# A change to a kernel

A Trainium2 kernel in Tile for eight cores. Each change is traced through the code before it is run; then its result is given, and at the end why.

## The inputs

From the reference program:

~~~python
D_MODEL = 1024
BATCH = 1
SEQ = 256
DEPTH = 1
CTX_LEN = 256
GRID_W = 64
F_GROUPS = 4
F_GROUP_DIM = 128
F_DIM = F_GROUPS * F_GROUP_DIM
NQK_HEADS = 4
NV_HEADS = 8
DK = 128
DV = 128
QK_DIM = NQK_HEADS * DK
V_DIM = NV_HEADS * DV
QKV_DIM = 2 * QK_DIM + V_DIM
CONV_K = 3
CHUNK = 64
BETA_OFF = QKV_DIM
A_OFF = BETA_OFF + 2 * NV_HEADS
GDN_IN_COLS = A_OFF + 2 * NV_HEADS
Z_OFF = GDN_IN_COLS
F_OFF = Z_OFF + V_DIM
GA_OFF = F_OFF + F_DIM
GB_OFF = GA_OFF + D_MODEL
IN_COLS = GB_OFF + D_MODEL
N_EXPERTS = 32
TOP_K = 4
D_EXPERT = D_MODEL
SWIGLU_ALPHA = 1.702
SWIGLU_LIMIT = 7.0
MOE_BLOCK = 128
EPS = 1e-6
kernel_name = 'hybrid_fnet_gdn_moe_dit_block'
_drawn_inputs = setup_float32
def setup_float32(seed: int = 0) -> dict:
    key = jax.random.key(0)
    ks = jax.random.split(key, 32)
    D = D_MODEL
    nrm = lambda k, shape, s: jax.random.normal(k, shape, jnp.float32) * s
    dt = jnp.exp(jax.random.uniform(ks[11], (DEPTH, 2, NV_HEADS), jnp.float32, math.log(1e-3), math.log(1e-1)))
    return {
        'x': nrm(ks[0], (BATCH, SEQ, D), 1.0),
        'c': nrm(ks[1], (BATCH, D), 1.0),
        'ctx': nrm(ks[2], (BATCH, CTX_LEN, D), 1.0),
        'c_ctx': nrm(ks[3], (D,), 1.0),
        'w_mod': nrm(ks[4], (DEPTH, D, 6 * D), 0.5 * D ** -0.5),
        'b_mod': nrm(ks[5], (DEPTH, 6 * D), 0.02),
        'norm1_g': 1.0 + nrm(ks[6], (DEPTH, D), 0.05),
        'norm2_g': 1.0 + nrm(ks[7], (DEPTH, D), 0.05),
        'w_in': nrm(ks[8], (DEPTH, D, IN_COLS), D ** -0.5),
        'conv_w': nrm(ks[9], (DEPTH, CONV_K, CONV_K, QKV_DIM), 1.0 / CONV_K),
        'a_log': jnp.log(jax.random.uniform(ks[10], (DEPTH, 2, NV_HEADS), jnp.float32, 1.0, 16.0)),
        'dt_bias': dt + jnp.log(-jnp.expm1(-dt)),
        'gdn_norm_g': 1.0 + nrm(ks[12], (DEPTH, DV), 0.05),
        'w_fourier_out': nrm(ks[13], (DEPTH, F_DIM, D), F_DIM ** -0.5),
        'w_gdn_out': nrm(ks[14], (DEPTH, V_DIM, D), V_DIM ** -0.5),
        'w_merge_out': nrm(ks[15], (DEPTH, D, D), D ** -0.5),
        'w_router': nrm(ks[16], (DEPTH, D, N_EXPERTS), D ** -0.5),
        'b_router': nrm(ks[17], (DEPTH, N_EXPERTS), 0.01),
        'w_gate': nrm(ks[18], (DEPTH, N_EXPERTS, D, D_EXPERT), D ** -0.5),
        'b_gate': nrm(ks[19], (DEPTH, N_EXPERTS, D_EXPERT), 0.01),
        'w_up': nrm(ks[20], (DEPTH, N_EXPERTS, D, D_EXPERT), D ** -0.5),
        'b_up': nrm(ks[21], (DEPTH, N_EXPERTS, D_EXPERT), 0.01),
        'w_down': nrm(ks[22], (DEPTH, N_EXPERTS, D_EXPERT, D), D_EXPERT ** -0.5),
        'b_down': nrm(ks[23], (DEPTH, N_EXPERTS, D), 0.01),
        'final_norm_g': 1.0 + nrm(ks[24], (D,), 0.05),
    }
def setup_float32(seed=0):
    import zlib
    import numpy as np
    out = dict(_drawn_inputs(seed))
    spreads = {}
    factors = {'ctx': 4.506,
     'c_ctx': 5.917,
     'norm1_g': 3.125,
     'gdn_norm_g': 6.589,
     'b_router': 40.194,
     'b_gate': 64.0,
     'b_up': 64.0,
     'b_down': 64.0,
     'norm2_g': 6.104}
    for name, (base, spread) in spreads.items():
        noise = np.random.default_rng([zlib.crc32(name.encode()), seed]).standard_normal(out[name].shape)
        drawn = base * np.exp(spread * noise) if base else spread * noise
        out[name] = __import__('jax').numpy.asarray(drawn.astype(out[name].dtype))
    for name, factor in factors.items():
        out[name] = (out[name] * factor).astype(out[name].dtype)
    return out
def setup_inputs():
    return {k: jnp.asarray(v).astype(jnp.bfloat16) for k, v in setup_float32(0).items()}
~~~

## The kernel

This version passes the check below. Parts that the changes do not touch are left out, as marked.

~~~python
import numpy as np
import ml_dtypes
import concourse.bass as bass
import concourse.tile as tile
from concourse import mybir
BF = mybir.dt.bfloat16
F32 = mybir.dt.float32
ACT = mybir.ActivationFunctionType
ALU = mybir.AluOpType
AX = mybir.AxisListType
GROUPS = [list(range(8))]
D = 1024
EPS = 1e-6
CAP = 96
NW = 8
BETA_OFF, A_OFF = 2048, 2064
Z_OFF = 2080
F_OFF = Z_OFF + 1024
GA_OFF = F_OFF + 512
GB_OFF = GA_OFF + 1024
def input_shard_spec():
    c = ("core_a", "core_b", "hbm")
    return {
        "w_gate": (None, c, None, None),
        "w_up": (None, c, None, None),
        "w_down": (None, c, None, None),
        "b_gate": (None, c, None),
        "b_up": (None, c, None),
        "b_down": (None, c, None),
    }
def _consts():
    i = np.arange(128)
    J, I = np.meshgrid(i, i, indexing="ij")
    parts = [np.eye(128), (J <= I), (J >= I), (J < I)]
    for s in range(7):
        b = 1 << s
        same = (J // (2 * b)) == (I // (2 * b))
        low = same & (J // b % 2 == 1) & (I // b % 2 == 0)
        parts.append(-1.0 * low)
        parts.append(-1.0 * low.T)
    a = np.concatenate([np.asarray(p, np.float32) for p in parts], axis=1)
    return a.astype(ml_dtypes.bfloat16)
def _dft():
    n = np.arange(256)
    al = 2 * np.pi * np.outer(n, n) / 256
# ... lines 46 to 55 left out
def kernel(tc, ins, outs):
    nc = tc.nc
    pid = nc.partition_id()
    PE, DVE, SC, GP = nc.tensor, nc.vector, nc.scalar, nc.gpsimd
    sbp = tc.sbuf_pool(name="sb", bufs=1)
    sb = sbp.__enter__()
# ... lines 62 to 64 left out
    NB = {"b": 6, "f": 2}
    def S(shape, dt=BF, name=None, tag=None):
        uid[0] += 1
        if tag is None:
            return sb.tile(shape, dt, name=name or f"t{uid[0]}")
        return sb.tile(shape, dt, tag=tag, bufs=1, name=name or f"t{uid[0]}")
    class View:
        def __init__(self, ap):
            self.ap_ = ap
        def __getitem__(self, k):
            return self.ap_[k]
    def composite(name, shapes, size=8192, tag="wexp", bufs=NW):
        t = sb.tile([128, size], BF, tag=tag, bufs=bufs, name=name)
        out, off = [], 0
        for sh in shapes:
            dt = BF
            if sh[-1] is F32:
                dt, sh = F32, sh[:-1]
            n = int(np.prod(sh)) * (2 if dt is F32 else 1)
            a = t[:, off:off + n]
            if dt is F32:
                a = a.bitcast(F32)
            nm = "abcde"[:len(sh)]
            if len(sh) > 1:
                a = a.rearrange("p (%s) -> p %s" % (" ".join(nm), " ".join(nm)), **dict(zip(nm, sh)))
            out.append(View(a))
            off += n
        assert off <= size, (name, off)
        return out
    def PS(dt=F32, tag="b"):
        uid[0] += 1
        return pp.tile([128, 512 if dt == F32 else 1024], dt, tag=tag, bufs=NB[tag], name=f"p{uid[0]}")
    def dma(out, in_):
        return nc.sync.dma_start(out=out, in_=in_)
    hold = []
    def mm(out, lhsT, rhs, start, stop):
        if hold:
            i_ = PE.matmul(out, lhsT=lhsT, rhs=rhs, start=start, stop=stop)
            j_ = hold.pop()
            if j_.ins.engine != i_.ins.engine:
                after(i_, j_)
            else:
                tc.add_manual_dep(i_.ins, j_.ins.name,
                                  mybir.DependencyInfo(mybir.DependencyClass.NoSync, mybir.DependencyReason.DATA), reason="order")
            return i_
        return PE.matmul(out, lhsT=lhsT, rhs=rhs, start=start, stop=stop)
    def act(out, in_, func, **kw):
        return SC.activation(out, in_, func, **kw)
    def sigm(t):
        act(t, t, ACT.Exp, scale=-1.0)
        act(t, t, ACT.Ln, bias=1.0)
        act(t, t, ACT.Exp, scale=-1.0)
    def gather(dst, src, pat="R p f -> S p R f"):
        with tc.collective(replica_groups=GROUPS, shared_outs=[dst[:]], sems=1) as cc:
            (recv,) = cc.sems
            tr = cc.remote_dma_broadcast_einops(dst[:], src[:], remote_sem=recv, repeat=pat)
            cc.wait_inc(recv, 16, acquire=[dst[:]])
        return tr
    def after(i, j):
        tc.add_manual_dep(i.ins, j.ins.name,
                          mybir.DependencyInfo(mybir.DependencyClass.Sync, mybir.DependencyReason.DATA), reason="order")
    EI = mybir.EngineType
    ms = tc.manual_schedule(engines={EI.Activation})
    ms.__enter__()
    LE, SL = "natural_log_exp_and_others", "silu_and_others"
    fl = "p a b -> p (a b)"
    fl3 = "p a b c -> p (a b c)"
    cst_d = nc.inline_tensor(_consts(), name="cst")
    lt_np, dd_np = _dft()
    lt_d = nc.inline_tensor(lt_np, name="dft_l")
    dd_d = nc.inline_tensor(dd_np, name="dft_d")
    ctx_t, x_t, wm1, junk, junk2 = composite("bigA", [(2, 1024), (2, 1024), (8, 256), (1024,), (1024,)])
    uT, wm2 = composite("bigB", [(8, 512), (8, 512)])
    wk, wv, wq, wz, wf, wga, wgb, dd, dgl = composite("bigC", [(8, 128)] * 7 + [(256,), (6, 128)])
    dg, pc, px, sqk, sqq, sl1 = composite("bigD", [(27, 128), (3, 258), (3, 6, 66), (512,), (256,), (3, 512)])
    uw, ATt, Stt, Xt, Yt, yh, slx = composite(
        "bigH", [(2, 4, 256), (4, 128), (6, 128), (2, 512), (2, 512), (2, 128), (2, 512, F32)])
    xmin, ebc, E2b, rn1, zr, fT, fa = composite(
        "midE", [(2, 512, F32), (2, 256, F32), (2, 4, 128), (512, F32), (2, 128, F32), (256,), (2, 256)], 6400, "midE", 1)
    rn0, kT, qT, kv, U, E2, kED, G = composite(
        "midF", [(256, F32), (512,), (256,), (2, 4, 128), (2, 4, 128), (2, 4, 128), (2, 2, 4, 128), (2, 256)],
        6912, "midF", 1)
    IAt, QK, qE = composite("midG", [(7, 2, 512), (2, 2, 128), (2, 256)], 8192, "midG", 1)
    kE, kD = View(kED[:, 0]), View(kED[:, 1])
    SC.dma_start(out=x_t[:], in_=ins["x"][0].rearrange("(a p) d -> p a d", p=128))
    SC.preload_act_table_set(LE)
    rowE = S([32, 128])
    dma(rowE[0:8, :], ins["c"][0].rearrange("(k p) -> k p", p=128))
    dma(rowE[8:16, :], ins["c_ctx"][:].rearrange("(k p) -> k p", p=128))
    dma(rowE[16:24, :], ins["norm1_g"][0].rearrange("(k p) -> k p", p=128))
    ident = S([128, 128], name="ident")
    cst = S([128, 17, 128], name="cst_sb")
    cdv = cst_d[:, :].rearrange("p (a b) -> p a b", b=128)
    dma(ident[:], cdv[:, 0, :])
    ident = ident[:]
    ustrict = cst[:, 2, :]
    wmod = ins["w_mod"][0].rearrange("(k p) n -> p k n", p=128)
    rowB = S([2, 128])
    dma(rowB[:], ins["b_mod"][0, bass.ds(pid * 256, 256)].rearrange("(j p) -> j p", p=128))
    dma(wm1[:], wmod[:, :, bass.ds(pid * 256, 256)])
    dma(ctx_t[:], ins["ctx"][0].rearrange("(a p) d -> p a d", p=128))
    win = ins["w_in"][0].rearrange("(k p) n -> p k n", p=128)
    def wcols(t, off, n=128):
        return dma(t[:], win[:, :, bass.ds(off, n)])
    qh = pid // 2
    wab32 = S([128, 8, 32])
    dma(wab32[:], win[:, :, BETA_OFF:BETA_OFF + 32])
    cwr = S([27, 128])
    cwd = ins["conv_w"][0].rearrange("a b c -> (a b) c")
    dma(cwr[9:18, :], cwd[:, bass.ds(qh * 128 + 512, 128)])
    dma(cwr[18:27, :], cwd[:, bass.ds(pid * 128 + 1024, 128)])
    dma(cwr[0:9, :], cwd[:, bass.ds(qh * 128, 128)])
    al_sb = S([128, 2, 8])
    dma(al_sb[:], ins["a_log"][0].partition_broadcast(128))
    dtb_sb = S([128, 2, 8])
    dma(dtb_sb[:], ins["dt_bias"][0].partition_broadcast(128))
    wcols(wk, qh * 128 + 512)
    epsc = S([128, 1], F32)
    DVE.memset(epsc[:], EPS)
    qbias = S([128, 1], F32)
    DVE.memset(qbias[:], float(np.log(128.0 ** -0.5)))
    ones_bf = S([128, 128])
    DVE.memset(ones_bf[:], 1.0)
    ones_f = S([128, 128], F32)
    DVE.memset(ones_f[:], 1.0)
    iota = S([128, CAP])
    GP.iota(iota[:], pattern=[[1, CAP]], base=0, channel_multiplier=0, allow_small_or_imprecise_dtypes=True)
    for t_ in (Xt, Yt):
        GP.tensor_copy(t_[:].rearrange("p d (u i) -> p (d u) i", u=4), ident.unsqueeze(1).to_broadcast([128, 8, 128]))
    GP.memset(pc[:], 0.0)
    GP.memset(px[:], 0.0)
    pve = PS(BF)
    PE.transpose(pve[:, 0:24], rowE[0:24, :], ident[0:24, 0:24])
    PE.transpose(pve[:, 32:34], rowB[:], ident[0:2, 0:2])
    vE = S([128, 40], F32)
    DVE.tensor_copy(vE[:, 0:24], pve[:, 0:24])
# ... lines 201 to 203 left out
    sgc = S([128, 16], F32)
    act(sgc[:], vE[:, 0:16], ACT.Exp, scale=-1.0)
    DVE.tensor_scalar(out=sgc[:], in0=sgc[:], scalar1=1.0, scalar2=None, op0=ALU.add)
    DVE.reciprocal(out=sgc[:], in_=sgc[:])
    DVE.tensor_tensor(out=sgc[:], in0=sgc[:], in1=vE[:, 0:16], op=ALU.mult)
# ... lines 209 to 211 left out
    DVE.tensor_tensor(out=sc[:, 1], in0=sgv, in1=sc[:, 0], op=ALU.subtract)
# ... lines 213 to 220 left out
    DVE.tensor_tensor(out=m1[:], in0=mh[:, :, 0:2], in1=mh[:, :, 2:4], op=ALU.add)
# ... lines 222 to 236 left out
    rowL = S([77, 128])
    dma(rowL[0:4, :], ins["b_mod"][0, bass.ds(pid * 512 + 2048, 512)].rearrange("(j p) -> j p", p=128))
    dma(rowL[4:12, :], ins["norm2_g"][0].rearrange("(k p) -> k p", p=128))
    dma(rowL[12:44, :], ins["b_gate"][0].rearrange("e (k p) -> (e k) p", p=128))
    dma(rowL[44:76, :], ins["b_up"][0].rearrange("e (k p) -> (e k) p", p=128))
    dma(rowL[76:77, :], ins["norm2_g"][0:1, bass.ds(pid * 128, 128)])
    gn_sb = S([128, 128])
    dma(gn_sb[:], ins["gdn_norm_g"][0].partition_broadcast(128))
    fgo = S([128, 128])
    dma(fgo[:], ins["final_norm_g"][bass.ds(pid * 128, 128)].partition_broadcast(128))
    wfo = S([128, 4, 128])
    dma(wfo[:], ins["w_fourier_out"][0].rearrange("(k p) n -> p k n", p=128)[:, :, bass.ds(pid * 128, 128)])
    wgo = S([128, 8, 128])
    dma(wgo[:], ins["w_gdn_out"][0].rearrange("(k p) n -> p k n", p=128)[:, :, bass.ds(pid * 128, 128)])
    wmo = S([128, 8, 128])
    dma(wmo[:], ins["w_merge_out"][0].rearrange("(k p) n -> p k n", p=128)[:, :, bass.ds(pid * 128, 128)])
    xs = S([128, 2, 128])
    dma(xs[:], ins["x"][0].rearrange("(a p) d -> p a d", p=128)[:, :, bass.ds(pid * 128, 128)])
    wro = S([128, 32])
    dma(wro[:], ins["w_router"][0, bass.ds(pid * 128, 128), :])
    brb = S([128, 32])
    dma(brb[:], ins["b_router"][0].partition_broadcast(128))
    wtiles = {}
    wdma = []
    def wload(idx):
        e, m = divmod(idx, 3)
        t = sb.tile([128, 8, 1024], BF, tag="wexp", bufs=NW, name=f"wexp{idx}")
        src = ins[("w_gate", "w_up", "w_down")[m]][0, e].rearrange("(k p) n -> p k n", p=128)
        for h in range(8):
            i = nc.sync.dma_start(out=t[:, h, :], in_=src[:, h, :])
            wdma.append(i)
            if len(wdma) > 3:
                after(i, wdma[-4])
        wtiles[idx] = t
    for idx in range(3):
        wload(idx)
    m1v = m1a[:].rearrange("p r (j s) -> p (r j) s", s=2)
    gsc = S([128, 8, 2], F32)
    with tc.high_priority():
        DVE.tensor_scalar(out=gsc[:], in0=m1v[:, 8:16, :], scalar1=1.0, scalar2=None, op0=ALU.add)
        DVE.tensor_tensor(out=gsc[:], in0=gsc[:], in1=g1v.unsqueeze(2).to_broadcast([128, 8, 2]), op=ALU.mult)
    cw = S([128, 32], F32)
    pcw = PS(BF)
    PE.transpose(pcw[:, 0:27], cwr[:], ident[0:27, 0:27])
    DVE.tensor_copy(cw[:, 0:27], pcw[:, 0:27])
    GP.memset(IAt[:], 0.0)
    for t in (1, 2):
        for w in range(9):
            (DVE if t == 1 else GP).tensor_scalar(out=dg[:, 9 * t + w, :], in0=ident, scalar1=cw[:, 9 * t + w:9 * t + w + 1],
                                                      scalar2=None, op0=ALU.mult)
    ss = S([128, 4], F32)
    rs = S([128, 4], F32)
    for st in (1, 0):
        src = x_t if st else ctx_t
        act(junk[:], src[:, 0, :], ACT.Square, accum_out=ss[:, 2 * st:2 * st + 1])
        DVE.scalar_tensor_tensor(out=junk2[:], in0=src[:, 1, :], scalar=1.0, in1=src[:, 1, :], op0=ALU.mult,
                                 op1=ALU.mult, accum_out=ss[:, 2 * st + 1:2 * st + 2])
        act(rs[:, 2 * st:2 * st + 2], ss[:, 2 * st:2 * st + 2], ACT.Ln, scale=1.0 / D, bias=epsc[:])
        act(rs[:, 2 * st:2 * st + 2], rs[:, 2 * st:2 * st + 2], ACT.Exp, scale=-0.5)
        for b in range(2):
            DVE.tensor_scalar(out=dgl[:, 2 * st + b, :], in0=ident, scalar1=rs[:, 2 * st + b:2 * st + b + 1], scalar2=None,
                              op0=ALU.mult)
            if st:
                DVE.scalar_tensor_tensor(out=dgl[:, 4 + b, :], in0=ident, scalar=rs[:, 2 + b:3 + b], in1=dgl[:, 2 + b, :],
                                         op0=ALU.mult, op1=ALU.subtract)
    def warm(n):
        pw = PS(tag="f")
        hold.append(last)
        for _ in range(n):
            mm(pw[:], ident, x_t[:, 0, 0:512], True, True)
    for st in (1, 0):
        src = x_t if st else ctx_t
# ... lines 309 to 338 left out
    silu = {t: sl1[:, t, :] for t in range(3)}
    def conv(t, wt, tag, dep=None):
        pq = PS(tag=tag)
        lo = 256 if t == 0 else 0
# ... lines 343 to 358 left out
    DVE.tensor_scalar(out=beta[:], in0=abs_[:, 0:2, :], scalar1=-40.0, scalar2=None, op0=ALU.max)
    pvk = conv(1, wk, "b")
    ksx = slx[:, 0, :]
    DVE.tensor_scalar(out=ksx, in0=pvk[:], scalar1=-40.0, scalar2=None, op0=ALU.max)
# ... lines 363 to 369 left out
    DVE.tensor_tensor(out=ya_[:], in0=abs_[:, 2:4, :], in1=dt_own[:].unsqueeze(2).to_broadcast([128, 2, 4]), op=ALU.add)
    nab = S([128, 2, 4], F32)
    DVE.scalar_tensor_tensor(out=nab[:], in0=ya_[:], scalar=-1.0, in1=ya_[:], op0=ALU.mult, op1=ALU.min)
# ... lines 373 to 378 left out
    DVE.scalar_tensor_tensor(out=lg[:], in0=ya_[:], scalar=0.0, in1=nab[:], op0=ALU.max, op1=ALU.add)
    DVE.scalar_tensor_tensor(out=lg[:], in0=lg[:], scalar=-1.0, in1=nea[:].unsqueeze(2).to_broadcast([128, 2, 4]),
                             op0=ALU.mult, op1=ALU.mult)
    lgs = S([128, 2, 2, 4])
    DVE.tensor_copy(lgs[:, 0], lg[:])
    DVE.tensor_tensor(out=lgs[:, 1], in0=lg[:], in1=lgs[:, 0], op=ALU.subtract)
# ... lines 385 to 395 left out
    DVE.tensor_tensor(out=ekd[:].rearrange(fl), in0=gcs[:, 8:16], in1=gcs[:, 0:8], op=ALU.subtract)
# ... lines 397 to 412 left out
    DVE.tensor_tensor(out=sqk[:], in0=silu[1], in1=silu[1], op=ALU.mult)
# ... lines 414 to 421 left out
    DVE.tensor_scalar(out=sqs[:, 0:4], in0=pss[:, 0:4], scalar1=EPS, scalar2=None, op0=ALU.add)
    DVE.reciprocal(out=rk2[:], in_=sqs[:, 0:4])
    DVE.tensor_tensor(out=br2[:], in0=beta[:], in1=rk2[:].unsqueeze(1).to_broadcast([128, 2, 4]), op=ALU.mult)
# ... lines 425 to 429 left out
        GP.tensor_tensor(out=E2[:, d_, 2:4], in0=E2[:, d_, 2:4], in1=cst[:, d_, :].unsqueeze(1).to_broadcast([128, 2, 128]), op=ALU.mult)
# ... lines 431 to 445 left out
    gya = S([128, 256], F32)
    def fill0():
        SC.copy(out=kv[:, 0].rearrange(fl), in_=ptk[:, 0:512])
        for d in range(2):
            GP.tensor_tensor(out=kE[:, d], in0=kv[:, 0], in1=eg[:, d, :].unsqueeze(2).to_broadcast([128, 4, 128]), op=ALU.mult)
        pvv = conv(2, wv, "f", silk_i)
        act(silu[2], pvv[:], ACT.Silu)
    def fill1():
        for w in range(9):
            DVE.tensor_scalar(out=dg[:, w, :], in0=ident, scalar1=cw[:, w:w + 1], scalar2=None, op0=ALU.mult)
        pvq = conv(0, wq, "f")
        act(silu[0][:, 256:512], pvq[:, 256:512], ACT.Silu)
        DVE.tensor_tensor(out=sqq[:], in0=silu[0][:, 256:512], in1=silu[0][:, 256:512], op=ALU.mult)
        pt = PS(BF, tag="f")
        for b in range(4):
            PE.transpose(pt[:, 128 * b:128 * b + 128], silu[2][:, 128 * b:128 * b + 128], ident)
        DVE.tensor_copy(kv[:, 1].rearrange(fl), pt[:, 0:512])
    def fill2():
        pz = PS(tag="f")
        for b in range(2):
            for k in range(8):
                mm(pz[:, 128 * b:128 * b + 128], uT[:, k, 256 + 128 * b:384 + 128 * b], wz[:, k, :], k == 0, k == 7)
        act(zr[:], pz[:, 0:256].rearrange("p (b c) -> p b c", b=2), ACT.Silu)
        GP.tensor_tensor(out=zg[:], in0=zr[:], in1=gn_sb[:].unsqueeze(1).to_broadcast([128, 2, 128]), op=ALU.mult)
        for d in range(2):
            GP.tensor_tensor(out=qE[:, d, :], in0=silu[0][:, 256:512], in1=ebc[:, d, :], op=ALU.mult)
    def fill3():
        pg_ = PS(tag="f")
        for i_, wt in enumerate((wga, wgb)):
# ... lines 475 to 477 left out
        GP.tensor_scalar(out=gab[:], in0=gab[:], scalar1=0.5, scalar2=0.5, op0=ALU.mult, op1=ALU.add)
# ... lines 479 to 481 left out
        DVE.tensor_scalar(out=bu1[:].rearrange(fl), in0=vL[:, 44:76], scalar1=1.0, scalar2=None, op0=ALU.add)
# ... lines 483 to 488 left out
        DVE.tensor_tensor(out=m2[:], in0=mh2[:, :, 0], in1=mh2[:, :, 1], op=ALU.add)
        DVE.tensor_tensor(out=m2[:], in0=m2[:], in1=vL[:, 0:4], op=ALU.add)
        gather(m2a, m2)
    def fill4():
        SC.preload_act_table_set(LE)
        psq = PS(tag="f")
        for b in range(2):
            mm(psq[:, b:b + 1], sqq[:, 128 * b:128 * b + 128], ones_bf[:, 0:1], True, True)
        DVE.tensor_scalar(out=sqs[:, 4:6], in0=psq[:, 0:2], scalar1=EPS, scalar2=None, op0=ALU.add)
# ... lines 498 to 502 left out
        DVE.tensor_tensor(out=ekd[:], in0=ekd[:], in1=rkb, op=ALU.mult)
        DVE.tensor_tensor(out=bro[:], in0=beta[:], in1=rkb, op=ALU.mult)
        GP.tensor_tensor(out=kv[:, 1], in0=kv[:, 1], in1=rinv[:].unsqueeze(2).to_broadcast([128, 4, 128]), op=ALU.mult)
# ... lines 506 to 511 left out
        for d in range(2):
            for b in range(2):
                DVE.scalar_tensor_tensor(out=QK[:, d, b], in0=pqk[:, 128 * b:128 * b + 128], scalar=rr[:, 2 + b:3 + b],
                                         in1=E2[:, d, 2 + b], op0=ALU.mult, op1=ALU.mult)
    def fill5():
        pf = PS(tag="f")
        for k in range(8):
# ... lines 519 to 532 left out
    fills = [fill0, fill1, fill2, fill3, fill4, fill5]
    def half(ap, b, t):
        return ap.rearrange("p (n t b) -> p n t b", t=2, b=b)[:, :, t, :]
    for s in range(7):
        B = 1 << s
        M = [IAt[:, s, d_, :] for d_ in range(2)]
# ... lines 539 to 548 left out
        for d_ in range(2):
            pY[d_] = PS()
            mm(pY[d_][:, 0:256], ident, half(Yt[:, d_, :], B, 1 - d_), True, False)
            for u in range(4):
                us = slice(128 * u, 128 * u + 128)
                mm(pY[d_][:, 64 * u:64 * u + 64], M[d_][:, us], half(Yt[:, d_, us], B, 1 - d_), False, u == 3)
            if s < 6:
                pX[d_] = PS()
                mm(pX[d_][:, 0:256], ident, half(Xt[:, d_, :], B, d_), True, False)
                for u in range(4):
                    us = slice(128 * u, 128 * u + 128)
                    mm(pX[d_][:, 64 * u:64 * u + 64], Yt[:, d_, us], half(M[d_][:, us], B, d_), False, u == 3)
        for d_ in range(2):
            if s < 6:
                o = half(Xt[:, d_, :], B, d_)
                i_ = pX[d_][:, 0:256].rearrange("p (n b) -> p n b", b=B)
                DVE.tensor_copy(o, i_) if d_ else SC.copy(out=o, in_=i_)
            o = half(Yt[:, d_, :], B, 1 - d_)
            i_ = pY[d_][:, 0:256].rearrange("p (n b) -> p n b", b=B)
            SC.copy(out=o, in_=i_) if d_ else DVE.tensor_copy(o, i_)
        if s < len(fills):
            with tc.high_priority(offset=-200):
                fills[s]()
    g2v = vL[:, 4:12]
    bgf = vL[:, 12:44].rearrange("p (e k) -> p e k", e=4)
    g2o = vL[:, 76:77]
    for idx in range(3, 8):
        wload(idx)
    with tc.high_priority(offset=-600):
        pya = PS(tag="f")
        for g in range(4):
            mm(pya[:, 0:256], wfo[:, g, :], ffa[:, 2 * g:2 * g + 2, :].rearrange(fl), g == 0, g == 3)
        DVE.tensor_tensor(out=gya[:], in0=gab[:, 0, :], in1=pya[:, 0:256], op=ALU.mult)
    for d_ in range(2):
        for h in range(2):
            pu = PS()
            for bb in range(2):
                b = 2 * h + bb
                us = slice(128 * b, 128 * b + 128)
                mm(pu[:, 256 * bb:256 * bb + 128], Yt[:, d_, us], kv[:, 1, b, :], True, True)
                mm(pu[:, 256 * bb + 128:256 * bb + 256], Yt[:, d_, us], kE[:, d_, b, :], True, True)
            for bb in range(2):
                b = 2 * h + bb
                if bb == 0:
                    act(uw[:, d_, b, :], pu[:, 0:256], ACT.Copy, scale=bro[:, d_, b:b + 1])
                else:
                    DVE.tensor_scalar(out=uw[:, d_, b, :], in0=pu[:, 256:512], scalar1=bro[:, d_, b:b + 1],
                                      scalar2=None, op0=ALU.mult)
    order = ((0, 1, 2, 3), (1, 0, 3, 2))
    AT = {}
    for i_ in (1, 2):
        for d_ in range(2):
            b = order[d_][i_]
# ... lines 602 to 625 left out
        DVE.tensor_tensor(out=G[:, d_, :], in0=qE[:, d_, :], in1=pgm[:, 0:256], op=ALU.subtract)
# ... lines 627 to 642 left out
    DVE.tensor_tensor(out=ro[:], in0=ro[:], in1=rr[:, 4:6], op=ALU.mult)
    for b in range(2):
        DVE.scalar_tensor_tensor(out=yh[:, b, :], in0=po[:, 128 * b:128 * b + 128], scalar=ro[:, b:b + 1],
                                 in1=zg[:, b, :], op0=ALU.mult, op1=ALU.mult)
# ... lines 647 to 656 left out
    gs2 = S([128, 8], F32)
    DVE.tensor_scalar(out=gs2[:], in0=m2g[:, 2, :], scalar1=1.0, scalar2=None, op0=ALU.add)
    DVE.tensor_tensor(out=gs2[:], in0=gs2[:], in1=g2v, op=ALU.mult)
    sh2 = m2g[:, 1, :]
    gs2o = S([128, 1], F32)
    DVE.scalar_tensor_tensor(out=gs2o[:], in0=own[:, 2:3], scalar=1.0, in1=g2o, op0=ALU.add, op1=ALU.mult)
# ... lines 663 to 669 left out
    DVE.tensor_scalar(out=wrs[:], in0=wrf[:], scalar1=gs2o[:], scalar2=None, op0=ALU.mult)
    dgg = S([128, 128], F32)
    DVE.tensor_scalar(out=dgg[:], in0=ident, scalar1=own[:, 3:4], scalar2=None, op0=ALU.mult)
# ... lines 673 to 686 left out
    DVE.tensor_tensor(out=tmp[:], in0=gab[:, 1, :], in1=pyb[:, 0:256], op=ALU.mult)
    DVE.tensor_tensor(out=mT[:], in0=tmp[:], in1=gya[:], op=ALU.add)
    mTa = S([128, 8, 256], name="mTa", tag="r1")
    gather(mTa, mT)
    pmg = PS()
    for k in range(8):
        mm(pmg[:, 0:256], wmo[:, k, :], mTa[:, k, :], k == 0, k == 7)
    x1f = S([128, 256], F32, tag="f2")
    DVE.scalar_tensor_tensor(out=x1f[:], in0=pmg[:, 0:256], scalar=own[:, 0:1], in1=xTo[:], op0=ALU.mult, op1=ALU.add)
    x1q = S([128, 256], F32, tag="f1")
    act(x1q[:], x1f[:], ACT.Square)
    plg = PS()
    for b in range(2):
        mm(plg[:, 40 * b:40 * b + 32], x1f[:, 128 * b:128 * b + 128], wrs[:], True, True)
        mm(plg[:, 40 * b + 32:40 * b + 33], x1q[:, 128 * b:128 * b + 128], ones_f[:, 0:1], True, True)
    DVE.tensor_copy(msg[:, 0:66].rearrange("p (a b) -> p a b", a=2),
                    plg[:, 0:80].rearrange("p (a b) -> p a b", a=2)[:, :, 0:33])
    x1T = S([128, 256], tag="h2")
    SC.copy(out=x1T[:], in_=x1f[:])
    px1 = PS(BF)
    for b in range(2):
        PE.transpose(px1[:, 128 * b:128 * b + 128], x1T[:, 128 * b:128 * b + 128], ident)
    x1o = S([128, 256])
    DVE.tensor_copy(x1o[:], px1[:, 0:256])
    lga, xe, Sr, Sw = composite("lateE", [(8, 98, F32), (2, 8, 2, CAP), (2, 4, CAP), (2, 4, CAP)], 6400, "midE", 1)
    x1a = S([128, 8, 256], name="x1a", tag="r0")
    with tc.collective(replica_groups=GROUPS, shared_outs=[lga[:], x1a[:]], sems=2) as cc:
        s1_, s2_ = cc.sems
        cc.remote_dma_broadcast_einops(lga[:], msg[:], remote_sem=s1_, repeat="R p f -> S p R f")
        cc.remote_dma_broadcast_einops(x1a[:], x1o[:], remote_sem=s2_, repeat="R p f -> S p R f")
        cc.wait_inc(s1_, 16, acquire=[lga[:]])
        cc.wait_inc(s2_, 16, acquire=[x1a[:]])
    x1v = x1a[:].rearrange("p k (b d) -> p k b d", b=2)
    lsum = S([128, 98], F32)
    DVE.tensor_reduce(out=lsum[:], in_=lga[:].rearrange("p r c -> p c r"), axis=AX.X, op=ALU.add)
    lbias = S([128, 32], F32)
    DVE.tensor_tensor(out=lbias[:], in0=lsum[:, 66:98], in1=brb[:], op=ALU.add)
    lsv = lsum[:, 0:66].rearrange("p (a b) -> p a b", a=2)
    r2 = S([128, 2], F32)
    act(r2[:], lsv[:, :, 32], ACT.Ln, scale=1.0 / D, bias=epsc[:])
    act(r2[:], r2[:], ACT.Exp, scale=-0.5)
    lgt = S([128, 2, 32], F32)
    lgo = S([128, 2, 4], F32)
# ... lines 730 to 734 left out
    msk = S([128, 2, 4], F32)
    mskb = S([128, 2, 4])
    wgt = S([128, 2, 4], F32)
    wgs = S([128, 2, 4], F32)
    mr = S([128, 2, 4], F32)
    for b in range(2):
        DVE.scalar_tensor_tensor(out=lgt[:, b, :], in0=lsv[:, b, 0:32], scalar=r2[:, b:b + 1], in1=lbias[:],
                                 op0=ALU.mult, op1=ALU.add)
        DVE.max(out=top[:, b, :], in_=lgt[:, b, :])
    DVE.tensor_copy(lgo[:], lgt[:, :, bass.ds(pid * 4, 4)])
    DVE.tensor_scalar(out=ntop[:], in0=top[:, :, 0], scalar1=-1.0, scalar2=None, op0=ALU.mult)
    for b in range(2):
        DVE.tensor_scalar(out=msk[:, b, :], in0=lgo[:, b, :], scalar1=top[:, b, 3:4], scalar2=None, op0=ALU.is_ge)
        act(exj[:, b, :], top[:, b, 0:4], ACT.Exp, bias=ntop[:, b:b + 1], accum_out=den[:, b:b + 1])
        act(exo[:, b, :], lgo[:, b, :], ACT.Exp, bias=ntop[:, b:b + 1])
    DVE.tensor_copy(mskb[:], msk[:])
    DVE.tensor_tensor(out=mr[:], in0=msk[:], in1=r2[:].unsqueeze(2).to_broadcast([128, 2, 4]), op=ALU.mult)
    SC.preload_act_table_set(SL)
    ppos = PS()
    mm(ppos[:, 0:4], ustrict, mskb[:, 0, :], True, True)
    mm(ppos[:, 4:8], ustrict, mskb[:, 1, :], True, False)
    mm(ppos[:, 4:8], ones_bf[:], mskb[:, 0, :], False, True)
    pos = S([128, 8], F32)
    DVE.tensor_copy(pos[:], ppos[:, 0:8])
    for e in range(4):
        for b in range(2):
            DVE.tensor_scalar(out=Sr[:, b, e, :], in0=iota[:], scalar1=pos[:, 4 * b + e:4 * b + e + 1],
                              scalar2=mr[:, b, e:e + 1], op0=ALU.is_equal, op1=ALU.mult)
    DVE.reciprocal(out=den[:], in_=den[:])
    for b in range(2):
        DVE.scalar_tensor_tensor(out=wgt[:, b, :], in0=exo[:, b, :], scalar=den[:, b:b + 1], in1=msk[:, b, :],
                                 op0=ALU.mult, op1=ALU.mult)
    DVE.tensor_scalar(out=wgs[:], in0=wgt[:], scalar1=1.0 / 1.702, scalar2=None, op0=ALU.mult)
    for e in range(4):
        for b in range(2):
            DVE.tensor_scalar(out=Sw[:, b, e, :], in0=iota[:], scalar1=pos[:, 4 * b + e:4 * b + e + 1],
                             scalar2=wgs[:, b, e:e + 1], op0=ALU.is_equal, op1=ALU.mult)
    SwT, x2a, gates_, ups_, sgs_, acts_ = composite(
        "lateF", [(4, 256), (8, 260), (8, CAP), (8, CAP), (8, CAP), (8, CAP)], 6912, "midF", 1)
    ot, yes_, bd = composite("lateG", [(2, 8, 128), (2, 1024), (1024,)], 8192, "midG", 1)
    dma(bd[0:4, :], ins["b_down"][0])
    for ep in range(2):
        for k in range(8):
            px_ = PS()
            for b in range(2):
                mm(px_[:, 0:2 * CAP], x1v[:, k, b, :], Sr[:, b, 2 * ep:2 * ep + 2].rearrange(fl), b == 0, b == 1)
            o = xe[:, ep, k].rearrange(fl)
            if k % 2 == 0:
                DVE.tensor_scalar(out=o, in0=px_[:, 0:2 * CAP], scalar1=gs2[:, k:k + 1], scalar2=sh2[:, k:k + 1],
                                  op0=ALU.mult, op1=ALU.add)
            else:
                act(o, px_[:, 0:2 * CAP], ACT.Identity, scale=gs2[:, k:k + 1], bias=sh2[:, k:k + 1])
    for e in range(4):
        gate, up, sg, at_ = gates_, ups_, sgs_, acts_
        for m_ in range(2):
            w_ = wtiles[3 * e + m_]
            dst, bia, lim = ((gate, bgf, 7.0), (up, bu1, 8.0))[m_]
            for hh in range(2):
                pg2 = PS()
                for h4 in range(4):
                    hc = 4 * hh + h4
                    for k in range(8):
                        mm(pg2[:, CAP * h4:CAP * h4 + CAP], w_[:, k, 128 * hc:128 * hc + 128], xe[:, e // 2, k, e % 2, :],
                           k == 0, k == 7)
                for h4 in range(4):
                    hc = 4 * hh + h4
                    DVE.tensor_scalar(out=dst[:, hc, :], in0=pg2[:, CAP * h4:CAP * h4 + CAP], scalar1=bia[:, e, hc:hc + 1],
                                      scalar2=lim, op0=ALU.add, op1=ALU.min)
                hs = slice(4 * hh, 4 * hh + 4)
                if m_ == 0:
                    act(sg[:, hs, :], gate[:, hs, :], ACT.Silu, scale=1.702)
                else:
                    DVE.scalar_tensor_tensor(out=at_[:, hs, :], in0=up[:, hs, :], scalar=-6.0, in1=sg[:, hs, :],
                                             op0=ALU.max, op1=ALU.mult)
            if 3 * e + m_ + NW < 12:
                wload(3 * e + m_ + NW)
        if e == 0:
            for e2_ in range(2):
                pst = PS(BF, tag="f")
                for f in range(2):
                    for b in range(2):
                        PE.transpose(pst[0:CAP, 256 * f + 128 * b:256 * f + 128 * b + 128], Sw[:, b, 2 * e2_ + f, :], ident)
                DVE.tensor_copy(SwT[0:CAP, 2 * e2_:2 * e2_ + 2, :].rearrange(fl), pst[0:CAP, 0:512])
            wgb_ = S([128, 2, 4])
            DVE.tensor_copy(wgb_[:], wgt[:])
            pwt = PS(BF, tag="f")
            for b in range(2):
                PE.transpose(pwt[0:4, 128 * b:128 * b + 128], wgb_[:, b, :], ident)
            wtT = S([4, 256])
            DVE.tensor_copy(wtT[:], pwt[0:4, 0:256])
            pout = [PS() for _ in range(4)]
            for b in range(2):
                for h in range(2):
                    mm(pout[2 * b + h][:], wtT[:, 128 * b:128 * b + 128], bd[0:4, 512 * h:512 * h + 512], True, False)
        w_ = wtiles[3 * e + 2]
        ye = View(yes_[0:CAP, e % 2, :])
        py = [PS(tag="f"), PS(tag="f")]
        for hc in range(8):
            for h in range(2):
                mm(py[h][0:CAP, :], at_[:, hc, :], w_[:, hc, 512 * h:512 * h + 512], hc == 0, hc == 7)
        if 3 * e + 2 + NW < 12:
            wload(3 * e + 2 + NW)
        SC.copy(out=ye[:, 0:512], in_=py[0][0:CAP, :])
        DVE.tensor_copy(ye[:, 512:1024], py[1][0:CAP, :])
        for h in range(2):
            for b in range(2):
                mm(pout[2 * b + h][:], SwT[0:CAP, e, 128 * b:128 * b + 128], ye[:, 512 * h:512 * h + 512], False, e == 3)
    SC.preload_act_table_set(LE)
    send = S([128, 8, 2, 128], name="send", tag="r0")
    for h in range(2):
        for b in range(2):
            o = send[:, 4 * h:4 * h + 4, b, :]
            i_ = pout[2 * b + h][:].rearrange("p (s d) -> p s d", s=4)
            if b == 0:
                DVE.tensor_copy(o, i_)
            else:
                SC.copy(out=o, in_=i_)
    rv = S([128, 8, 256], name="rv", tag="r1")
    with tc.collective(replica_groups=GROUPS, shared_outs=[rv[:]], sems=1) as cc:
        (recv,) = cc.sems
        cc.remote_dma_broadcast_einops(rv[:], send[:].rearrange("p s b d -> p s (b d)"), remote_sem=recv,
# ... lines 856 to 858 left out
    for r in range(8):
        mm(pfin[:, 0:256], ident, rv[:, r, :], r == 0, r == 7)
    x2f = S([128, 2, 128], F32, tag="f2")
    DVE.tensor_tensor(out=x2f[:], in0=pfin[:, 0:256].rearrange("p (b d) -> p b d", b=2),
                      in1=g2b[:].unsqueeze(1).to_broadcast([128, 2, 128]), op=ALU.mult)
    DVE.tensor_tensor(out=x2f[:], in0=x2f[:], in1=x1o[:].rearrange("p (b d) -> p b d", b=2), op=ALU.add)
    x2 = S([128, 260])
    s3p = S([128, 2], F32)
    oj2 = S([128, 256], tag="h1")
    for b in range(2):
        act(oj2[:, 128 * b:128 * b + 128], x2f[:, b, :], ACT.Square, accum_out=s3p[:, b:b + 1])
    DVE.tensor_tensor(out=x2[:, 0:256].rearrange("p (b d) -> p b d", b=2), in0=x2f[:],
                      in1=fgo[:].unsqueeze(1).to_broadcast([128, 2, 128]), op=ALU.mult)
    DVE.tensor_copy(x2[:, 256:258], s3p[:])
    DVE.tensor_tensor(out=x2[:, 258:260], in0=s3p[:], in1=x2[:, 256:258], op=ALU.subtract)
    gather(x2a, x2)
    x2v = x2a[:, :, 0:256].rearrange("p k (b d) -> p b k d", b=2)
    s3 = S([128, 2], F32)
    DVE.tensor_reduce(out=s3[:], in_=x2a[:, :, 256:260].rearrange("p r (h c) -> p c h r", h=2), axis=AX.XY, op=ALU.add)
    r3 = S([128, 2], F32)
    act(r3[:], s3[:], ACT.Ln, scale=1.0 / D, bias=epsc[:])
    act(r3[:], r3[:], ACT.Exp, scale=-0.5)
    od = outs[0][0].rearrange("(a p) d -> p a d", p=128)
    act(ot[:, 0], x2v[:, 0], ACT.Copy, scale=r3[:, 0:1])
    DVE.tensor_scalar(out=ot[:, 1], in0=x2v[:, 1], scalar1=r3[:, 1:2], scalar2=None, op0=ALU.mult)
    for b in (1, 0):
        nc.sync.dma_start(out=od[:, b, :], in_=ot[:, b].rearrange("p k d -> p (k d)"))
    ms.__exit__(None, None, None)
    psp.__exit__(None, None, None)
    sbp.__exit__(None, None, None)
~~~

## The check

Each version is built for the chip and then run in the instruction-level simulator with its race detector on. The run must end, and the outputs must be finite and agree with the reference within bounds. A version can fail by a data race, a semaphore race, a deadlock, NaN or inf, wrong values, a read of memory that it has not written, or a refusal by the build. The simulator fills memory that was never written with NaN and refuses most reads of bytes that still belong to an earlier tile. Tile gives a tile its slot at its first write; tiles of one tag take their slots in the order in which the code first writes them, while other ready work may be reordered; a deadlock over slots is found when the kernel is built.

## Change 1, to the kernel above

~~~diff
--- before.py
+++ after.py
@@ -12,7 +12,7 @@
 D = 1024
 EPS = 1e-6
 CAP = 96
-NW = 8
+NW = 9
 BETA_OFF, A_OFF = 2048, 2064
 Z_OFF = 2080
 F_OFF = Z_OFF + 1024
@@ -144,7 +144,7 @@
     rn0, kT, qT, kv, U, E2, kED, G = composite(
         "midF", [(256, F32), (512,), (256,), (2, 4, 128), (2, 4, 128), (2, 4, 128), (2, 2, 4, 128), (2, 256)],
         6912, "midF", 1)
-    IAt, QK, qE = composite("midG", [(7, 2, 512), (2, 2, 128), (2, 256)], 8192, "midG", 1)
+    IAt, QK, qE = composite("bigG", [(7, 2, 512), (2, 2, 128), (2, 256)])
     kE, kD = View(kED[:, 0]), View(kED[:, 1])
     SC.dma_start(out=x_t[:], in_=ins["x"][0].rearrange("(a p) d -> p a d", p=128))
     SC.preload_act_table_set(LE)
@@ -187,8 +187,8 @@
     DVE.memset(ones_bf[:], 1.0)
     ones_f = S([128, 128], F32)
     DVE.memset(ones_f[:], 1.0)
-    iota = S([128, CAP])
-    GP.iota(iota[:], pattern=[[1, CAP]], base=0, channel_multiplier=0, allow_small_or_imprecise_dtypes=True)
+    iota = S([128, 256])
+    GP.iota(iota[:], pattern=[[1, 256]], base=0, channel_multiplier=0, allow_small_or_imprecise_dtypes=True)
     for t_ in (Xt, Yt):
         GP.tensor_copy(t_[:].rearrange("p d (u i) -> p (d u) i", u=4), ident.unsqueeze(1).to_broadcast([128, 8, 128]))
     GP.memset(pc[:], 0.0)
@@ -258,15 +258,18 @@
     dma(brb[:], ins["b_router"][0].partition_broadcast(128))
     wtiles = {}
     wdma = []
+    def wsrc(e, m):
+        return ins[("w_gate", "w_up", "w_down")[m]][0, e].rearrange("(k p) n -> p k n", p=128)
     def wload(idx):
         e, m = divmod(idx, 3)
         t = sb.tile([128, 8, 1024], BF, tag="wexp", bufs=NW, name=f"wexp{idx}")
-        src = ins[("w_gate", "w_up", "w_down")[m]][0, e].rearrange("(k p) n -> p k n", p=128)
+        src = wsrc(e, m)
         for h in range(8):
             i = nc.sync.dma_start(out=t[:, h, :], in_=src[:, h, :])
             wdma.append(i)
-            if len(wdma) > 3:
-                after(i, wdma[-4])
+            lag = 4 if idx < 9 else 8
+            if len(wdma) > lag:
+                after(i, wdma[-1 - lag])
         wtiles[idx] = t
     for idx in range(3):
         wload(idx)
@@ -572,7 +575,7 @@
     g2v = vL[:, 4:12]
     bgf = vL[:, 12:44].rearrange("p (e k) -> p e k", e=4)
     g2o = vL[:, 76:77]
-    for idx in range(3, 8):
+    for idx in range(3, 9):
         wload(idx)
     with tc.high_priority(offset=-600):
         pya = PS(tag="f")
@@ -709,6 +712,9 @@
     x1o = S([128, 256])
     DVE.tensor_copy(x1o[:], px1[:, 0:256])
     lga, xe, Sr, Sw = composite("lateE", [(8, 98, F32), (2, 8, 2, CAP), (2, 4, CAP), (2, 4, CAP)], 6400, "midE", 1)
+    SwT, gate, up, sg, at_, bd, atx, Srx, Swx = composite(
+        "lateF", [(4, 256)] + [(8, CAP)] * 4 + [(1024,), (8, CAP), (2, CAP), (2, CAP)], 6912, "midF", 1)
+    dma(bd[0:4, :], ins["b_down"][0])
     x1a = S([128, 8, 256], name="x1a", tag="r0")
     with tc.collective(replica_groups=GROUPS, shared_outs=[lga[:], x1a[:]], sems=2) as cc:
         s1_, s2_ = cc.sems
@@ -754,66 +760,130 @@
     mm(ppos[:, 0:4], ustrict, mskb[:, 0, :], True, True)
     mm(ppos[:, 4:8], ustrict, mskb[:, 1, :], True, False)
     mm(ppos[:, 4:8], ones_bf[:], mskb[:, 0, :], False, True)
+    mm(ppos[:, 8:12], ones_bf[:], mskb[:, 0, :], True, False)
+    mm(ppos[:, 8:12], ones_bf[:], mskb[:, 1, :], False, True)
     pos = S([128, 8], F32)
     DVE.tensor_copy(pos[:], ppos[:, 0:8])
     for e in range(4):
         for b in range(2):
-            DVE.tensor_scalar(out=Sr[:, b, e, :], in0=iota[:], scalar1=pos[:, 4 * b + e:4 * b + e + 1],
+            DVE.tensor_scalar(out=Sr[:, b, e, :], in0=iota[:, 0:CAP], scalar1=pos[:, 4 * b + e:4 * b + e + 1],
                               scalar2=mr[:, b, e:e + 1], op0=ALU.is_equal, op1=ALU.mult)
+    cnt = S([1, 5], mybir.dt.int32)
+    cntf = S([1, 5], F32)
+    DVE.tensor_copy(cntf[:, 0:4], ppos[0:1, 8:12])
+    DVE.tensor_reduce(out=cntf[:, 4:5], in_=cntf[:, 0:4], axis=AX.X, op=ALU.max)
+    DVE.tensor_copy(cnt[:], cntf[:])
     DVE.reciprocal(out=den[:], in_=den[:])
     for b in range(2):
         DVE.scalar_tensor_tensor(out=wgt[:, b, :], in0=exo[:, b, :], scalar=den[:, b:b + 1], in1=msk[:, b, :],
                                  op0=ALU.mult, op1=ALU.mult)
     DVE.tensor_scalar(out=wgs[:], in0=wgt[:], scalar1=1.0 / 1.702, scalar2=None, op0=ALU.mult)
+    def modulated(o, i_, k, on_act):
+        if on_act:
+            act(o, i_, ACT.Identity, scale=gs2[:, k:k + 1], bias=sh2[:, k:k + 1])
+        else:
+            DVE.tensor_scalar(out=o, in0=i_, scalar1=gs2[:, k:k + 1], scalar2=sh2[:, k:k + 1], op0=ALU.mult, op1=ALU.add)
+    n2 = 2 * CAP
+    for ep in range(2):
+        for kq in range(4):
+            px_ = PS()
+            for kk in range(2):
+                for b in range(2):
+                    mm(px_[:, n2 * kk:n2 * kk + n2], x1v[:, 2 * kq + kk, b, :], Sr[:, b, 2 * ep:2 * ep + 2].rearrange(fl),
+                       b == 0, b == 1)
+            for kk in range(2):
+                modulated(xe[:, ep, 2 * kq + kk].rearrange(fl), px_[:, n2 * kk:n2 * kk + n2], 2 * kq + kk, kk % 2 == 1)
     for e in range(4):
         for b in range(2):
-            DVE.tensor_scalar(out=Sw[:, b, e, :], in0=iota[:], scalar1=pos[:, 4 * b + e:4 * b + e + 1],
-                             scalar2=wgs[:, b, e:e + 1], op0=ALU.is_equal, op1=ALU.mult)
-    SwT, x2a, gates_, ups_, sgs_, acts_ = composite(
-        "lateF", [(4, 256), (8, 260), (8, CAP), (8, CAP), (8, CAP), (8, CAP)], 6912, "midF", 1)
-    ot, yes_, bd = composite("lateG", [(2, 8, 128), (2, 1024), (1024,)], 8192, "midG", 1)
-    dma(bd[0:4, :], ins["b_down"][0])
-    for ep in range(2):
-        for k in range(8):
-            px_ = PS()
-            for b in range(2):
-                mm(px_[:, 0:2 * CAP], x1v[:, k, b, :], Sr[:, b, 2 * ep:2 * ep + 2].rearrange(fl), b == 0, b == 1)
-            o = xe[:, ep, k].rearrange(fl)
-            if k % 2 == 0:
-                DVE.tensor_scalar(out=o, in0=px_[:, 0:2 * CAP], scalar1=gs2[:, k:k + 1], scalar2=sh2[:, k:k + 1],
-                                  op0=ALU.mult, op1=ALU.add)
-            else:
-                act(o, px_[:, 0:2 * CAP], ACT.Identity, scale=gs2[:, k:k + 1], bias=sh2[:, k:k + 1])
-    for e in range(4):
-        gate, up, sg, at_ = gates_, ups_, sgs_, acts_
+            DVE.tensor_scalar(out=Sw[:, b, e], in0=iota[:, 0:CAP], scalar1=pos[:, 4 * b + e:4 * b + e + 1], scalar2=wgs[:, b, e:e + 1],
+                              op0=ALU.is_equal, op1=ALU.mult)
+    yes_ = S([128, 2, 1024], name="yes", tag="r1")
+    def gate_up(e, xin, w2, at_):
         for m_ in range(2):
-            w_ = wtiles[3 * e + m_]
             dst, bia, lim = ((gate, bgf, 7.0), (up, bu1, 8.0))[m_]
             for hh in range(2):
-                pg2 = PS()
+                pg2 = PS(tag="bf"[m_])
                 for h4 in range(4):
                     hc = 4 * hh + h4
                     for k in range(8):
-                        mm(pg2[:, CAP * h4:CAP * h4 + CAP], w_[:, k, 128 * hc:128 * hc + 128], xe[:, e // 2, k, e % 2, :],
-                           k == 0, k == 7)
+                        mm(pg2[:, CAP * h4:CAP * h4 + CAP], w2[m_][:, k, 128 * hc:128 * hc + 128], xin(k), k == 0, k == 7)
                 for h4 in range(4):
                     hc = 4 * hh + h4
-                    DVE.tensor_scalar(out=dst[:, hc, :], in0=pg2[:, CAP * h4:CAP * h4 + CAP], scalar1=bia[:, e, hc:hc + 1],
-                                      scalar2=lim, op0=ALU.add, op1=ALU.min)
+                    DVE.tensor_scalar(out=dst[:, hc, :], in0=pg2[:, CAP * h4:CAP * h4 + CAP],
+                                      scalar1=bia[:, e, hc:hc + 1], scalar2=lim, op0=ALU.add, op1=ALU.min)
                 hs = slice(4 * hh, 4 * hh + 4)
                 if m_ == 0:
                     act(sg[:, hs, :], gate[:, hs, :], ACT.Silu, scale=1.702)
                 else:
                     DVE.scalar_tensor_tensor(out=at_[:, hs, :], in0=up[:, hs, :], scalar=-6.0, in1=sg[:, hs, :],
                                              op0=ALU.max, op1=ALU.mult)
-            if 3 * e + m_ + NW < 12:
-                wload(3 * e + m_ + NW)
+    def down(w_, ye, at_):
+        py = [PS(), PS()]
+        for h in range(2):
+            for hc in range(8):
+                mm(py[h][0:CAP, :], at_[:, hc, :], w_[:, hc, 512 * h:512 * h + 512], hc == 0, hc == 7)
+            if h == 0:
+                SC.copy(out=ye[:, 0:512], in_=py[0][0:CAP, :])
+            else:
+                DVE.tensor_copy(ye[:, 512:1024], py[1][0:CAP, :])
+    def combine(swt, ye, stop):
+        for h in range(2):
+            for b in range(2):
+                mm(pout[2 * b + h][:], swt(b), ye[:, 512 * h:512 * h + 512], False, stop)
+    def extra(e, p, wx):
+        ye = yes_[0:CAP, 1, :]
+        xex = xe[:, 0].rearrange("p k a c -> p (k a c)")[:, 0:8 * CAP].rearrange("p (k c) -> p k c", k=8)
+        swx = xe[0:CAP, 0].rearrange("p k a c -> p (k a c)")[:, 8 * CAP:8 * CAP + 256]
+        n = min(CAP, 256 - CAP * p)
+        io = iota[:, CAP * p:CAP * p + n]
+        if n < CAP:
+            DVE.memset(Srx[:], 0.0)
+            DVE.memset(Swx[:], 0.0)
+        for b in range(2):
+            DVE.tensor_scalar(out=Srx[:, b, 0:n], in0=io, scalar1=pos[:, 4 * b + e:4 * b + e + 1],
+                              scalar2=mr[:, b, e:e + 1], op0=ALU.is_equal, op1=ALU.mult)
+            DVE.tensor_scalar(out=Swx[:, b, 0:n], in0=io, scalar1=pos[:, 4 * b + e:4 * b + e + 1],
+                              scalar2=wgs[:, b, e:e + 1], op0=ALU.is_equal, op1=ALU.mult)
+        for kq in range(2):
+            px_ = PS(tag="f")
+            for kk in range(4):
+                k = 4 * kq + kk
+                for b in range(2):
+                    mm(px_[:, CAP * kk:CAP * kk + CAP], x1v[:, k, b, :], Srx[:, b], b == 0, b == 1)
+            for kk in range(4):
+                k = 4 * kq + kk
+                modulated(xex[:, k, :], px_[:, CAP * kk:CAP * kk + CAP], k, k % 2 == 1)
+        pst = PS(BF, tag="f")
+        for b in range(2):
+            PE.transpose(pst[0:CAP, 128 * b:128 * b + 128], Swx[:, b], ident)
+        DVE.tensor_copy(swx, pst[0:CAP, 0:256])
+        gate_up(e, lambda k: xex[:, k, :], wx, atx)
+        down(wx[2], ye, atx)
+        combine(lambda b: swx[:, 128 * b:128 * b + 128], ye, False)
+    def overflow():
+        with tc.If(cmx > CAP):
+            wx = [sb.tile([128, 8, 1024], BF, tag="wexp", bufs=NW, name=f"wx{m_}") for m_ in range(3)]
+            for e in range(4):
+                with tc.If(cnts[e] > CAP):
+                    for m_ in range(3):
+                        nc.sync.dma_start(out=wx[m_][:], in_=wsrc(e, m_))
+                    extra(e, 1, wx)
+                    p = 2
+                    while CAP * p < 256:
+                        with tc.If(cnts[e] > CAP * p):
+                            extra(e, p, wx)
+                        p += 1
+    for e in range(4):
+        ye = yes_[0:CAP, e % 2, :]
+        gate_up(e, lambda k: xe[:, e // 2, k, e % 2, :], [wtiles[3 * e], wtiles[3 * e + 1]], at_)
+        for idx in range(2 * e + NW, min(2 * e + NW + 2, 12)):
+            wload(idx)
         if e == 0:
             for e2_ in range(2):
                 pst = PS(BF, tag="f")
                 for f in range(2):
                     for b in range(2):
-                        PE.transpose(pst[0:CAP, 256 * f + 128 * b:256 * f + 128 * b + 128], Sw[:, b, 2 * e2_ + f, :], ident)
+                        PE.transpose(pst[0:CAP, 256 * f + 128 * b:256 * f + 128 * b + 128], Sw[:, b, 2 * e2_ + f], ident)
                 DVE.tensor_copy(SwT[0:CAP, 2 * e2_:2 * e2_ + 2, :].rearrange(fl), pst[0:CAP, 0:512])
             wgb_ = S([128, 2, 4])
             DVE.tensor_copy(wgb_[:], wgt[:])
@@ -826,19 +896,13 @@
             for b in range(2):
                 for h in range(2):
                     mm(pout[2 * b + h][:], wtT[:, 128 * b:128 * b + 128], bd[0:4, 512 * h:512 * h + 512], True, False)
-        w_ = wtiles[3 * e + 2]
-        ye = View(yes_[0:CAP, e % 2, :])
-        py = [PS(tag="f"), PS(tag="f")]
-        for hc in range(8):
-            for h in range(2):
-                mm(py[h][0:CAP, :], at_[:, hc, :], w_[:, hc, 512 * h:512 * h + 512], hc == 0, hc == 7)
-        if 3 * e + 2 + NW < 12:
-            wload(3 * e + 2 + NW)
-        SC.copy(out=ye[:, 0:512], in_=py[0][0:CAP, :])
-        DVE.tensor_copy(ye[:, 512:1024], py[1][0:CAP, :])
-        for h in range(2):
-            for b in range(2):
-                mm(pout[2 * b + h][:], SwT[0:CAP, e, 128 * b:128 * b + 128], ye[:, 512 * h:512 * h + 512], False, e == 3)
+        if e == 3:
+            overflow()
+        down(wtiles[3 * e + 2], ye, at_)
+        if e == 0:
+            cnts = [nc.values_load(cnt[0:1, e_:e_ + 1], min_val=0, max_val=256) for e_ in range(4)]
+            cmx = nc.values_load(cnt[0:1, 4:5], min_val=0, max_val=256)
+        combine(lambda b: SwT[0:CAP, e, 128 * b:128 * b + 128], ye, e == 3)
     SC.preload_act_table_set(LE)
     send = S([128, 8, 2, 128], name="send", tag="r0")
     for h in range(2):
@@ -871,6 +935,7 @@
                       in1=fgo[:].unsqueeze(1).to_broadcast([128, 2, 128]), op=ALU.mult)
     DVE.tensor_copy(x2[:, 256:258], s3p[:])
     DVE.tensor_tensor(out=x2[:, 258:260], in0=s3p[:], in1=x2[:, 256:258], op=ALU.subtract)
+    x2a = S([128, 8, 260], name="x2a", tag="r0")
     gather(x2a, x2)
     x2v = x2a[:, :, 0:256].rearrange("p k (b d) -> p b k d", b=2)
     s3 = S([128, 2], F32)
@@ -878,6 +943,7 @@
     r3 = S([128, 2], F32)
     act(r3[:], s3[:], ACT.Ln, scale=1.0 / D, bias=epsc[:])
     act(r3[:], r3[:], ACT.Exp, scale=-0.5)
+    ot = S([128, 2, 8, 128], name="ot", tag="r1")
     od = outs[0][0].rearrange("(a p) d -> p a d", p=128)
     act(ot[:, 0], x2v[:, 0], ACT.Copy, scale=r3[:, 0:1])
     DVE.tensor_scalar(out=ot[:, 1], in0=x2v[:, 1], scalar1=r3[:, 1:2], scalar2=None, op0=ALU.mult)
~~~

### Trace

1. The diff, hunk by hunk.
   - `NW` goes from 8 to 9. This touches the slots of tag `wexp`.
   - `IAt, QK, qE` leave tag `midG` for a `wexp` slot named `bigG`.
   - `iota` grows from 96 to 256 columns.
   - `wsrc` is split out of `wload`. The DMA lag becomes 4, or 8 from idx 9 on.
   - The preload loop becomes `range(3, 9)`.
   - `lateF` is written earlier with new contents, including `bd`, `atx`, `Srx` and `Swx`. `bd` is loaded there.
   - `ppos[:, 8:12]`, `cnt` and `cntf` hold expert counts. The `xe` build uses two k per bank.
   - `yes_` moves to tag `r1`. `gate_up`, `down`, `combine`, `extra` and `overflow` are new, with runtime `If` blocks. `values_load` fills registers.
   - `x2a` moves to tag `r0` and `ot` to tag `r1`.

2. Slots of `wexp`. Do nine suffice? The composites `bigA`, `bigB`, `bigC`, `bigD`, `bigH` and `bigG` take six, and wexp0 to wexp2 take three, so the total is 9. `GP.memset(IAt[:], 0.0)` comes after `wload(0..2)` and finds the ninth slot free. wexp3 to wexp8 then need all six composites released.
   - The last printed read of `bigG` is `qE` in `DVE.tensor_tensor(out=G[:, d_, :], in0=qE...`. `bigH` holds `yh`, written after that line.
   - Some lines there are left out. The old `lateG` took the `midG` slot with `dma(bd...)` much later, so they may lie anywhere before that point.
   - The release of `bigG` needs only the scan's compute in the printed lines, and no later weight load.

3. Later loads. `range(2 * e + NW, min(2 * e + NW + 2, 12))` gives 9, 10 at e=0; 11 at e=1; `range(13, 12)`, which is empty, at e=2; and nothing at e=3. All of 0 to 11 are loaded once.
   - wexp9 and wexp10 take the slots of wexp0 and wexp1, whose last readers are in `gate_up(0)`, just before in the code.
   - wexp11 takes wexp2's slot. Its reader `down(wtiles[2])` stands earlier in the code. No cycle appears.

4. Overflow slots. At e=3 the three `wx` tiles come after `gate_up(3)`. The live tile is wexp11, and wexp3 to wexp10 have had their last reads. Eight slots can be had for three tiles, so holding wexp11 across the block blocks nothing.

5. The lag. `after(i, wdma[-1 - lag])` with `len(wdma) > lag`: at length 5, index -5 is the first DMA; from wexp9 on, index -9 is eight back. Every edge points to an earlier DMA.

6. Sizes. `bigG` is 7168 + 512 + 512 = 8192 elements, exactly the slot. `lateF` is 1024 + 4·768 + 1024 + 768 + 192 + 192 = 6272, within 6912. For SBUF, one more slot of 16384 B replaces `midG` of 16384 B. `iota` adds 320 B, `r0` grows from 4096 to 4160 B, and the counts add a few bytes. Growth is under half a KiB and the total cannot be formed.

7. Early `lateF`. Tag `midF` has one buffer. Does `dma(bd[0:4, :], ...)` land on live bytes? The earlier tile holds `kT`, `kv`, `E2`, `kED` and `G`, whose printed uses precede `po`, before the merge gather. A first write waits for that tile's release. Nothing between old and new position reads `lateF` names.

8. Counts. `mm(ppos[:, 8:12], ..., True, False)` clears the bank's written-bits, as the Trainium skill's PSUM page says of a first matmul. Columns 0:4 and 4:8 have finished accumulating, and the clear leaves data alone. The second matmul adds to 8:12 only. `cntf[:, 0:4]` is written before the max, and `cnt` is copied after `cntf[:, 4:5]`, so all five int32 exist before `values_load`. VectorE reading PSUM partition 0 into fp32 is legal.

9. `xe` build. n2 = 192; kk=0 uses columns 0:192 and kk=1 uses 192:384, within 512. The second start follows the completed first group. Indices `2 * kq + kk` run 0 to 7 for both ep. Even k goes to VectorE and odd k to ScalarE, as before. `iota[:, 0:CAP]` against `pos` gives the same one-hot. Integers to 255 are exact in bf16.

10. PSUM slots. `pout` holds four of six `b` slots from e=0. `py = [PS(), PS()]` takes the last two. `gate_up(1)` then asks for `b` for m_=0 and must wait for `SC.copy(out=ye[:, 0:512]...)` and the VectorE copy. Could the manually ordered ScalarE block that? Its order is the copy in `down(0)` first, then the `Silu` of `gate_up(1)`; the copy needs only `py[0]`. It resolves. m_=1 uses `f` (two slots), emptied by VectorE.
    Within `gate_up`, `at_` of expert 1 overwrites what `down(0)` read; that is an ordinary tracked dependency.

11. `down` and `combine`. Each `py[h]` group runs hc 0 to 7, start first. `pout` is opened by the `bd` matmul with start True before any `combine`; every later one has start False, and e=3 carries stop. `ye` is rows 0:96 of `yes_`, with both halves written before reading.

12. Tags `r0` and `r1`. In the printed lines, the order in `r1` is mTa, yes, rv, ot; in `r0` it is x1a, send, x2a. `x1v` is read in `extra` before `send` is written. Suspicion: a peer could write this core's `x2a` while its `send` is still leaving to a third core. `x2a` is a `shared_outs` of the collective in `gather`, and a collective's peers wait for its ready signals, which depend on the slot being released. The same holds for `rv` following `yes_`. The gathered `x2` has columns 0:256, 256:258 and 258:260 all written. `ot` comes after `pfin` has consumed `rv`.

13. Inside `extra`, if taken. p=1: n=96, iota 96:192. p=2: n=64, iota 192:256, with `Srx` and `Swx` memset first. p=3 ends the loop, since 288 exceeds 256. `xex` is elements 0:768 of `xe[:, 0]` and `swx` is 768:1024 of 1536. Those belonged to experts 0 and 1, finished by then; `gate_up(3)` reads `xe[:, 1]`.
    `atx` keeps expert 3's `at_` intact for `down(wtiles[11])`. `yes_[0:CAP, 1]` is rewritten only after `extra` used it. Each `wx` is loaded under the same condition that reads it.

14. Is the branch taken? Mean load is 256·4/32 = 32 tokens against 96, and the earlier version, which dropped rows beyond 96, passes; the skip is therefore probable. Either path adds up correctly.

15. Closures. `pout`, `cnts` and `cmx` are bound at e=0 before the e=3 call. The lambdas run within their own iteration. `gate`, `up`, `sg` and `at_` now come from `lateF`.

16. Weighing. No certain fault was found. The riskiest new access is the runtime `If` under a manually ordered ScalarE, with `pout` open and pool tiles first written inside. Its registers are loaded at e=0 from fully written `cnt`, and its slots are free by step 4. Next is the remote write into `x2a` over `send`, closed by `shared_outs=[dst[:]]`. The forecast is a pass, with remaining doubt over how the builder treats the nested blocks.

Verdict before the run: it passes the check (chance of passing: 77 in 100).

### Result

The version passed the check.

## Why change 1 passed

A near version deadlocked:

~~~text
concourse.bass_interp.DeadlockException: Deadlock detected!
Tile rv_3947 (needed by I-3948, InstRemoteDMABroadcastHostgenTriggerAnt from kernel.py::919) is waiting for a slot of tag 'r1' of pool 'sb' (bufs=1); all of that tag's slots are held by yes_1391.
Tile wx00_2198 (needed by I-2196, BassTileConditionalBlock from kernel.py::864) is waiting for a slot of tag 'wexp' of pool 'sb' (bufs=9); only 1 of that tag's slots is held (by wexp11_1835), but this control-flow block can't start until as many are free as its body uses.
If the tiles on a line above must be live at the same time, raise bufs= for their tag or give some of them another tag.
[cut]
~~~

From that version to this one:

~~~diff
--- before.py
+++ after.py
@@ -863,11 +863,9 @@
     def overflow():
         with tc.If(cmx > CAP):
+            wx = [sb.tile([128, 8, 1024], BF, tag="wexp", bufs=NW, name=f"wx{m_}") for m_ in range(3)]
             for e in range(4):
                 with tc.If(cnts[e] > CAP):
-                    wx = []
                     for m_ in range(3):
-                        t = sb.tile([128, 8, 1024], BF, tag="wexp", bufs=NW, name=f"wx{e}{m_}")
-                        nc.sync.dma_start(out=t[:], in_=wsrc(e, m_))
-                        wx.append(t)
+                        nc.sync.dma_start(out=wx[m_][:], in_=wsrc(e, m_))
                     extra(e, 1, wx)
                     p = 2
~~~

The easiest place to break was the slot demand of `with tc.If(cmx > CAP):`. The rule comes from the message: a control-flow block "can't start until as many are free as its body uses". At `overflow()` only wexp11 still holds a slot, so 8 of the 9 `wexp` slots can be free. wexp11 is read by `down(wtiles[3 * e + 2], ye, at_)`, which is coded after the block. The `py` tiles of that `down` are of tag `b`, as are tiles first written in `extra`, and tiles of one tag take their slots in code order, so it most likely cannot move ahead.

The line `wx = [sb.tile(...) for m_ in range(3)]`, outside the expert loop, asks for 3 tiles, and 3 fit in 8.

In the near version `t = sb.tile(...)` stood inside both loops: 4 experts times 3 gives 12 tiles. The message prints no count, but it names the conditional block waiting with only wexp11 held, so the body needed more than 8; whether it asked for 9 or for as many as 12 is not shown. With a need of 9 the block waits for wexp11's slot while wexp11's last reader most likely waits for the block; with a need above 9 the block could never start. `rv` waiting behind `yes_` in `r1` is a consequence: `yes_` is still needed by the final `down` and `combine`. The build found this deadlock, so the near version gave no program. The passing version's branch contents were checked for slots; whether the branch was taken is not shown.

On a chip. No chip run of this version is shown, and a pass in the simulator leaves that open.

The trace in hindsight. Step 4 decided it: three `wx` tiles against eight available slots while wexp11 stays live, which is the comparison of need against free slots that the near version's message turns on. Recounted: 9 slots hold wexp3 to wexp11, and after `gate_up(3)` only wexp11 is still to be read. The sums in step 6 (8192, 6272) and the load indices in step 3 also hold. Steps 2 and 7 rest partly on left-out lines for the last uses of `bigG` and `midF`; the pass settles that those slots are released in time. Step 14's untaken branch is a guess that the result does not settle. The doubt in step 16 about nested blocks in the build is settled.

To carry over. When pool tiles of one tag are first written inside a Tile conditional and a tile of that tag that the block does not use is still read after it, count every tile of that tag that the whole block uses, nested arms and unrolled loops included, against the slots left by such tiles that are still read after the block.
